# A change to a kernel

A Trainium2 kernel in raw Bass. Each change is traced through the code before it is run; then its result is given, and at the end why.

## The inputs

From the reference program:

~~~python
D_MODEL = 1024
BATCH = 1
SEQ = 512
DEPTH = 1
DEC_BATCH = 8
DEC_SEQ = 8
PAST_LEN = 512
PAGE_SIZE = 128
DA_HEADS = 8
DA_DK = 64
DA_DV = 2 * DA_DK
DA_QK_W = DA_HEADS * 2 * DA_DK
DA_V_W = DA_HEADS * DA_DV
Q_BLOCK = 128
CHUNK = 128
SG_GROUPS = 8
SG_WIDTH = 1024
SG_GDIM = SG_WIDTH // SG_GROUPS
N_MEM = 256
MX_HEADS = 4
MX_DH = 256
MX_W = MX_HEADS * MX_DH
N_BUCKETS = 32
MAX_DISTANCE = 128
N_BRANCH = 3
BR_IN = DA_V_W + SG_WIDTH + MX_W
IN_W = 2 * DA_QK_W + DA_V_W + 2 * SG_WIDTH + MX_W + N_BRANCH * D_MODEL
D_FF = -(-8 * D_MODEL // (3 * 256)) * 256
RMS_EPS = 1e-6
NEG_INF = -1e30
kernel_name = "gated_parallel_diffattn_chunkgmlp_memxattn_step"
_drawn_inputs = setup_inputs
def setup_inputs(seed: int = 0) -> dict:
    key = jax.random.key(seed)
    ks = jax.random.split(key, 32)
    n_pages = PAST_LEN // PAGE_SIZE
    used = DEC_BATCH * n_pages
    n_pool = used + (-(-used // 4))
    f32 = jnp.float32
    def nrm(k, shape, scale=1.0):
        return jax.random.normal(k, shape, f32) * scale
    page_table = jax.random.permutation(ks[7], n_pool)[:used].reshape(DEC_BATCH, n_pages).astype(jnp.int32)
    return {
        "x_prompt": nrm(ks[0], (BATCH, SEQ, D_MODEL)),
        "x_sample": nrm(ks[1], (DEC_BATCH, DEC_SEQ, D_MODEL)),
        "mem_prompt": nrm(ks[2], (BATCH, N_MEM, D_MODEL)),
        "cache_da_k": nrm(ks[3], (DEPTH, n_pool, PAGE_SIZE, DA_HEADS, 2 * DA_DK)),
        "cache_da_v": nrm(ks[4], (DEPTH, n_pool, PAGE_SIZE, DA_HEADS, DA_DV)),
        "cache_mem_k": nrm(ks[5], (DEPTH, DEC_BATCH, N_MEM, MX_HEADS, MX_DH)),
        "cache_mem_v": nrm(ks[6], (DEPTH, DEC_BATCH, N_MEM, MX_HEADS, MX_DH)),
        "page_table": page_table,
        "g_attn": 1.0 + nrm(ks[8], (DEPTH, D_MODEL), 0.05),
        "w_in": nrm(ks[9], (DEPTH, D_MODEL, IN_W), D_MODEL ** -0.5),
        "da_lam": nrm(ks[10], (DEPTH, 4, DA_DK), 0.1),
        "da_subln": 1.0 + nrm(ks[11], (DEPTH, DA_DV), 0.05),
        "rel_bias": nrm(ks[12], (N_BUCKETS, DA_HEADS), 0.5),
        "sg_norm": 1.0 + nrm(ks[13], (DEPTH, SG_WIDTH), 0.05),
        "sg_w": nrm(ks[14], (DEPTH, SG_GROUPS, CHUNK, CHUNK), CHUNK ** -0.5),
        "sg_b": 1.0 + nrm(ks[15], (DEPTH, SG_GROUPS, CHUNK), 0.1),
        "g_mem": 1.0 + nrm(ks[16], (DEPTH, D_MODEL), 0.05),
        "w_mem_kv": nrm(ks[17], (DEPTH, D_MODEL, 2 * MX_W), D_MODEL ** -0.5),
        "w_branch": nrm(ks[18], (DEPTH, BR_IN, D_MODEL), (BR_IN // N_BRANCH) ** -0.5),
        "w_out": nrm(ks[19], (DEPTH, D_MODEL, D_MODEL), D_MODEL ** -0.5),
        "g_ffn": 1.0 + nrm(ks[20], (DEPTH, D_MODEL), 0.05),
        "w_up": nrm(ks[21], (DEPTH, D_MODEL, 2 * D_FF), D_MODEL ** -0.5),
        "w_down": nrm(ks[22], (DEPTH, D_FF, D_MODEL), D_FF ** -0.5),
        "g_final": 1.0 + nrm(ks[23], (D_MODEL,), 0.05),
    }
def setup_inputs(seed=0):
    import zlib
    import numpy as np
    out = dict(_drawn_inputs(seed))
    spreads = {}
    factors = {}
    for name, (base, spread) in spreads.items():
        noise = np.random.default_rng([zlib.crc32(name.encode()), seed]).standard_normal(out[name].shape)
        drawn = base * np.exp(spread * noise) if base else spread * noise
        out[name] = __import__('jax').numpy.asarray(drawn.astype(out[name].dtype))
    for name, factor in factors.items():
        out[name] = (out[name] * factor).astype(out[name].dtype)
    return out
~~~

## The kernel

This version passes the check below. Parts that the changes do not touch are left out, as marked.

~~~python
from contextlib import ExitStack
import concourse.bass as bass
from concourse import mybir
F32 = mybir.dt.float32
F32R = mybir.dt.float32r
I32 = mybir.dt.int32
ALU = mybir.AluOpType
ACT = mybir.ActivationFunctionType
AX = mybir.AxisListType
P = 128
D = 1024
KT = D // P
SEQ = 512
NB, TS = 8, 8
NS = NB * TS
# ... lines 16 to 18 left out
PAST, PAGE = 512, 128
PAGES = PAST // PAGE
KEYS = PAST + TS
# ... lines 22 to 44 left out
def decoder_layer(nc, xT, memT, w_stream, page_table, cache_k, cache_v, mem_k, mem_v, consts,
                  bias_select, params, sg_norm, sg_bias, sg_wT,
                  yT, kT_out, v_out, vs_out, mkT_out, mv_out, vn_out):
    ctx = ExitStack()
    with ctx:
        base = (nc.sbuf_base + 63) // 64 * 64
        top = nc.sbuf_usable_end
        class Region:
            def __init__(self, at):
                self.at = at
            def take(self, name, shape, dtype=F32):
                size = 4
                for n in shape[1:]:
                    size *= n
                t = nc.alloc_sbuf_tensor_at(name, shape, dtype, offset=self.at)
                self.at += (size + 31) // 32 * 32
                assert self.at <= top, (name, self.at, top)
                return t
        whole = Region(base)
        w_raw = whole.take("w_raw", [P, 2, D])
        w_hi = whole.take("w_hi", [P, 2, D], F32R)
        w_lo = whole.take("w_lo", [P, 2, D], F32R)
# ... lines 67 to 69 left out
        pages = whole.take("pages", [1, NB * PAGES], I32)
        lam_w = whole.take("lam_w", [1, 2 * DK + 8])
        diag_at = whole.at
        diag = whole.take("diag", [P, 5, P])
        x_sb = whole.take("x_sb", [P, KT, T])
        h_at = whole.at
        h_hi = whole.take("h_hi", [P, KT, T], F32R)
        h_lo = whole.take("h_lo", [P, KT, T], F32R)
        o_at = whole.at
        o_hi = whole.take("o_hi", [P, KT, T], F32R)
        o_lo = whole.take("o_lo", [P, KT, T], F32R)
        merged_at = whole.at
        merged = whole.take("merged", [P, KT, T])
        z_at = whole.at
        tail = Region(top - 4 * 6 * T - 64)
        tail.at = tail.at // 32 * 32
        tail_at = tail.at
# ... lines 87 to 91 left out
        da = Region(merged_at)
# ... lines 93 to 96 left out
        aT_s = da.take("aT_s", [P, (PAGES + 1) * 64])
        b_sel = Region(da.at).take("b_sel", [BUCKETS + 1, REV])
        masked_s = da.take("masked_s", [64, D])
        o_s = da.take("o_s", [64, 2, DV])
        assert da.at <= z_at
        da = Region(z_at)
        qT = da.take("qT", [P, KT, T])
        kT = da.take("kT", [P, KT, T])
        v_nat = da.take("v_nat", [P, QT + 1, D])
        assert da.at <= tail_at, (da.at, tail_at)
        v_new = Region(tail_at).take("v_new", [P, D])
        turn = scaled
        da = Region(o_at)
# ... lines 110 to 115 stand in the diff
        logit_p = da.take("logit_p", [P, 2, 2, SEQ])
        a_p = da.take("a_p", [P, 2, SEQ])
        aT_p = da.take("aT_p", [P, 2, SEQ])
        o_p = da.take("o_p", [P, 2, SEQ])
        assert da.at <= merged_at
        sg = Region(z_at)
        s_nat = sg.take("s_nat", [P, QT + 1, D])
        s_slot = sg.take("s_slot", [P, 2, QT + 1, P])
        uT = sg.take("uT", [P, KT, T])
        norm_b = sg.take("norm_b", [P, D])
        sgb_b = sg.take("sgb_b", [P, GROUPS, P])
        sg_w = sg.take("sg_w", [P, GROUPS, P])
        sg_ws = Region(diag_at).take("sg_ws", [NS, GROUPS, NS])
        mixed = scaled[:, 0, :]
        assert sg.at <= tail_at, (sg.at, tail_at)
        mx = Region(z_at)
        zmT = mx.take("zmT", [P, KT, T])
        kmT = mx.take("kmT", [P, KT, MEM])
        m_x = Region(mx.at).take("m_x", [P, KT, MEM])
        vm_nat = mx.take("vm_nat", [P, MT, D])
        mx2 = Region(mx.at)
        m_hi = mx.take("m_hi", [P, KT, MEM], F32R)
        m_lo = mx.take("m_lo", [P, KT, MEM], F32R)
        assert mx.at <= tail_at, (mx.at, tail_at)
# ... lines 140 to 144 left out
        mx3 = Region(mx2.at)
        p_m = mx2.take("p_m", [P, QT, MEM])
        pT_m = mx2.take("pT_m", [P, MT, SEQ])
        masked_m = mx3.take("masked_m", [32, D])
        o_m = mx3.take("o_m", [32, 2, MXD])
        assert mx2.at <= tail_at
        mx2 = Region(o_at)
        km_pg = mx2.take("km_pg", [P, 2, KT, MEM])
        vm_pg = mx2.take("vm_pg", [P, 2, MT, D])
        wo = Region(z_at)
        m2_hi = wo.take("m2_hi", [P, KT, T], F32R)
        m2_lo = wo.take("m2_lo", [P, KT, T], F32R)
        assert wo.at <= tail_at
        ff = Region(o_at)
        g_hi = ff.take("g_hi", [P, FT, T], F32R)
        g_lo = ff.take("g_lo", [P, FT, T], F32R)
        assert ff.at <= tail_at, (ff.at, tail_at)
        y_sb = Region(h_at).take("y_sb", [P, KT, T])
# ... lines 163 to 180 left out
        def sem(name):
            return ctx.enter_context(nc.semaphore(name))
# ... lines 183 to 221 left out
        y_ready = sem("y_ready")
        turned = sem("turned")
        nat_done = sem("nat_done")
        o_hi_done = sem("o_hi_done")
        o_lo_done = sem("o_lo_done")
        merged_done = sem("merged_done")
        ffn_hi = sem("ffn_hi")
        ffn_lo = sem("ffn_lo")
        stored = sem("stored")
        vs_stored = sem("vs_stored")
# ... lines 232 to 237 stand in the diff
        s_neg = sem("s_neg")
        s_exp = sem("s_exp")
        s_rc = sem("s_rc")
        s_coef = sem("s_coef")
        s_comb = sem("s_comb")
        s_aT = sem("s_aT")
        s_pv = sem("s_pv")
        s_masked = sem("s_masked")
        s_osum = sem("s_osum")
        s_oss = sem("s_oss")
# ... lines 248 to 251 left out
        s_oout = sem("s_oout")
        p_bias = sems("p_bias")
        p_q = sem("p_q")
# ... lines 255 to 309 left out
        bias_sd = nc.dram_tensor("bias_sd", [HEADS, 2, TS, KEYS], F32, kind="Internal").ap()
        bias_pd = nc.dram_tensor("bias_pd", [HEADS, P, SEQ], F32, kind="Internal").ap()
        def wait(eng, s, value):
            if not isinstance(value, int) or value > 0:
                eng.wait_ge(s, value)
        def settle(eng, i):
            if not isinstance(i, int):
                eng.sem_inc(waits_passed, 1)
# ... lines 318 to 332 left out
        def _(sp):
            def load_w(p, u):
                wait(sp, w_lo_done, p - 1)
                sp.dma_start(w_raw[:, u, :], w_stream[bass.ds(p, 1)].rearrange("a p n -> (a p) n"))\
                    .then_inc(w_loaded[u], 16)
            def stream(start, end):
                with sp.Fori(start // 2, end // 2) as i:
                    for u in range(2):
                        load_w(2 * i + u, u)
            def page_of(b):
                return [sp.value_load(pages[0:1, bass.ds(b * PAGES + j, 1)], min_val=0,
                                      max_val=cache_k.shape[0] - 1) for j in range(PAGES)]
            def key_pages(b, at):
                wait(sp, s_scores, b)
                for j in range(PAGES):
# ... lines 348 to 371 stand in the diff
            sp.dma_start(par[:, :], params).then_inc(cst_loaded, 16)
            sp.dma_start(b_sel[:, :], bias_select).then_inc(cst_loaded, 16)
            for u in range(2):
                load_w(u, u)
            sp.dma_start(pages[:, :], page_table).then_inc(cst_loaded, 16)
            sp.wait_ge(line_ready, 2)
            sp.dma_start(line_d, rel_line[:, :]).then_inc(line_stored, 16)
            sp.wait_ge(line_stored, 16)
            for c in range(2):
                sp.dma_start(bias_sd[:, c], bass.AP(tensor=line_d.tensor, offset=TS - 1,
                                                    ap=[[REV, HEADS], [-1, TS], [1, KEYS]]))\
                    .then_inc(bias_skewed, 16)
            sp.dma_start(bias_pd, bass.AP(tensor=line_d.tensor, offset=KEYS - 1 - (SEQ - P),
                                          ap=[[REV, HEADS], [-1, P], [1, SEQ]])).then_inc(bias_skewed, 16)
            stream(2, FIRST["k"])
            sp.wait_ge(bias_skewed, 48)
            sp.wait_ge(cst_loaded, 64)
            sp.dma_start(bias_s[:, :], bias_sd.rearrange("h c t k -> (h c t) k")).then_inc(bias_s_loaded, 16)
# ... lines 390 to 396 stand in the diff
            load_keys(1)
# ... lines 398 to 408 stand in the diff
            peeled(sp, HEADS // 2, load_bias)
            stream(FIRST["da_branch"] + 2, FIRST["s"])
            sp.wait_ge(o_lo_done, KT)
            sp.wait_ge(stored, 32)
            sp.dma_start(norm_b[:, :], bass.AP(tensor=sg_norm.tensor, offset=0, ap=[[0, P], [1, D]])).then_inc(sg_loaded, 16)
            sp.dma_start(sgb_b[:, :, :], bass.AP(tensor=sg_bias.tensor, offset=0, ap=[[0, P], [P, GROUPS], [1, P]])).then_inc(sg_loaded, 16)
            sp.dma_start(sg_w[:, :, :], sg_wT).then_inc(sg_loaded, 16)
            sp.wait_ge(g_zero, 1)
            for b in range(NB):
                sp.dma_start(sg_ws[b * TS:(b + 1) * TS, :, b * TS:(b + 1) * TS], sg_wT[0:TS, :, 0:TS],
# ... lines 419 to 424 left out
            def load_mem(i):
                for e in range(2):
                    b = 2 * i + e
                    wait(sp, m_scores, b - 1)
                    sp.dma_start(km_pg[:, e], mem_k[bass.ds(b, 1)].rearrange("a p (f m) -> (a p) f m", f=KT))\
                        .then_inc(km_loaded[e], 16)
                    wait(sp, m_pv, b - 1)
                    sp.dma_start(vm_pg[:, e], mem_v[bass.ds(b, 1)].rearrange("a (m p) n -> (a p) m n", p=P))\
# ... lines 433 to 445 left out
        def _(act):
            def split_hi(p, u):
                act.wait_ge(w_loaded[u], 16 * (p // 2 + 1) if isinstance(p, int) else 8 * (p - u) + 16)
# ... lines 449 to 489 left out
            for stage, dst, scale in (("q", qT, DK ** -0.5), ("k", kT, 1.0)):
                with act.Fori(0, 4) as i:
                    for u in range(2):
                        p = FIRST[stage] + 2 * i + u
                        evacuate(p, u, halves(dst[:, bass.ds(2 * i + u, 1), :].rearrange("p a n -> p (a n)")),
# ... lines 495 to 505 left out
            def s_output(b):
                act.wait_ge(s_oT, b + 1)
                nc.scalar.activation(qT[:, :, bass.ds(SEQ + b * TS, TS)],
                                     bank(6)[:, 0:64].rearrange("p (h t) -> p h t", h=HEADS), ACT.Copy,
                                     scale=col(N_SUBG)).then_inc(s_oout, 1)
# ... lines 511 to 514 left out
            def s_body(i):
                for e in range(2):
                    b = 2 * i + e
                    if not isinstance(b, int) or b >= 3:
                        s_output(b - 3)
                    act.wait_ge(s_neg, b + 1)
                    nc.scalar.activation(logit_s[:, e, :], logit_s[:, e, :], ACT.Exp, bias=col(S_NEG),
                                         accum_out=col(S_SUM)).then_inc(s_exp, 1)
                    if not isinstance(b, int) or b >= 2:
                        s_square(b - 2)
            peeled(act, NB // 2, s_body, 2)
            s_output(NB - 3)
# ... lines 527 to 533 stand in the diff
                    m, w = n % 2, (n % 4 + 1) * P
                    act.wait_ge(p_neg, 8 * hp + n + 1)
                    for c in range(2):
                        last = nc.scalar.activation(logit_p[:, m, c, 0:w], logit_p[:, m, c, 0:w], ACT.Exp,
                                                    bias=col(P_NEG + 2 * m + c), accum_out=col(P_SUM + 2 * m + c))
                    last.then_inc(p_exp, 1)
                def turned_probs(n):
                    hp = hp0
                    m, w = n % 2, (n % 4 + 1) * P
                    act.wait_ge(p_turn, 8 * hp + n + 1)
                    wait(act, p_pv, 8 * hp + n - 1)
                    nc.scalar.activation(aT_p[:, m, 0:w], bank(2 + m)[:, 0:w], ACT.Copy).then_inc(p_aT, 1)
                def squares(e, hp):
                    act.wait_ge(p_pv, 8 * hp + 4 * e + 4)
                    for i in range(QT):
                        last = nc.scalar.activation(rms_b[:, i * DV:(i + 1) * DV], bank(e)[:, i * DV:(i + 1) * DV], ACT.Square,
                                                    accum_out=col(P_SS + 4 * e + i))
                    last.then_inc(p_oss, 1)
                def output(e, hp):
                    act.wait_ge(p_oT, 2 * hp + e + 1)
                    nc.scalar.activation(qT[:, bass.ds(2 * hp + e, 1), 0:SEQ].rearrange("p a n -> p (a n)"),
                                         bank(e), ACT.Copy, scale=col(N_SUBG)).then_inc(p_oout, 1)
# ... lines 556 to 574 stand in the diff
            def branch(stage):
                def body(i):
                    p = FIRST[stage] + 2 * i
                    act.wait_ge(acc_free[1], FIRST[stage] // 2 + i)
                    evacuate(p, 0, halves(gate[:, :]), ACT.Sigmoid)
                    split_hi(p + 2, 0)
                    act.wait_ge(mm_done, p + 2)
                    split_hi(p + 3, 1)
                with act.Fori(0, KT) as i:
                    body(i)
# ... lines 585 to 589 left out
            for j in range(QT + 1):
                rows = P if j < QT else NS
                place = s_slot[:, :, :, :].rearrange("p a j d -> p (a j d)") if j == QT else \
                    uT[:, :, :].rearrange("p k n -> p (k n)")[:, j * D:(j + 1) * D]
                last = nc.scalar.activation(place[0:rows, 0:D], s_nat[0:rows, j, :], ACT.Square, accum_out=col(G_SS + j, rows))
            last.then_inc(g_ss, 1)
            act.wait_ge(g_ss, 1)
            with act.Fori(0, 4) as i:
                for u in range(2):
                    p = FIRST["u"] + 2 * i + u
                    evacuate(p, u, halves(uT[:, bass.ds(2 * i + u, 1), :].rearrange("p a n -> p (a n)")),
# ... lines 601 to 610 left out
            def zm_body(i):
                for u in range(2):
                    p = FIRST["zm"] + 2 * i + u
                    evacuate(p, u, halves(zmT[:, bass.ds(2 * i + u, 1), :].rearrange("p a n -> p (a n)")),
# ... lines 615 to 622 left out
            with act.Fori(0, 4) as i:
                for u in range(2):
                    p = FIRST["mk"] + 2 * i + u
                    evacuate(p, u, kmT[:, bass.ds(2 * i + u, 1), :].rearrange("p a n -> p (a n)"), n=1)
                    split_hi(p + 2, u)
            turning("mv", 2 * KT, n=1)
            def m_output(b):
                act.wait_ge(m_oT, b + 1)
                out = zmT[:, :, bass.ds(SEQ + b * TS, TS)].rearrange("p (h f) t -> p f h t", f=2)
# ... lines 632 to 635 left out
            def m_body(i):
                for e in range(2):
# ... lines 638 to 641 left out
                    if not isinstance(i, int):
# ... lines 643 to 649 left out
            def c_output(h):
                act.wait_ge(c_pv, h + 1)
                for f in range(2):
                    last = nc.scalar.activation(zmT[:, bass.ds(2 * h + f, 1), 0:SEQ].rearrange("p a n -> p (a n)"),
                                                bank(f), ACT.Copy)
                last.then_inc(c_oout, 1)
            def c_body(h):
# ... lines 657 to 662 left out
                if not isinstance(h, int):
# ... lines 664 to 677 left out
            def resid_square(n, count):
                wait(act, summed, n + 2 * KT)
                nc.scalar.activation(square[:, :], x_sb[:, bass.ds(n - count, 1), :].rearrange("p a n -> p (a n)"),
# ... lines 681 to 690 left out
            with act.Fori(0, FT) as i:
# ... lines 692 to 698 left out
                nc.scalar.activation(g_hi[:, bass.ds(i, 1), :].rearrange("p a n -> p (a n)"), scaled[:, 0, :],
                                     ACT.Copy).then_inc(ffn_hi, 1)
            def down_body(i):
                for f in range(2):
                    for c in range(3):
                        q = 3 * f + c
                        p = FIRST["down"] + 6 * i + q
                        if isinstance(i, int) and p + 2 >= PANELS:
# ... lines 707 to 716 left out
        def _(dve):
# ... lines 718 to 768 left out
            def turning(stage, nat, count, sampled=True):
                with dve.Fori(0, 4) as i:
                    for u in range(2):
# ... lines 772 to 775 left out
                        last = nc.vector.tensor_copy(nat[:, 0:nt, bass.ds(n * P, P)],
                                                     bank(4 + u)[:, 0:nt * P].rearrange("p (j d) -> p j d", j=nt))
                        if sampled:
                            last = nc.vector.tensor_copy(nat[0:NS, QT, bass.ds(n * P, P)], bank(6 + u)[0:NS, 0:P])
# ... lines 780 to 783 left out
            def s_heads(b):
                dve.wait_ge(s_pv, b + 1)
                nc.vector.tensor_tensor(masked_s[:, :].rearrange("p (h d) -> p h d", h=HEADS),
                                        ps4[0:64, 0:2, :].rearrange("p a (h d) -> p (a h) d", d=DV),
                                        cst[0:64, C_M8:C_M8 + 8].unsqueeze(2).to_broadcast([64, HEADS, DV]),
                                        ALU.mult).then_inc(s_masked, 1)
                dve.wait_ge(s_masked, b + 1)
                nc.vector.tensor_reduce(o_s[:, 0, :], masked_s[:, :].rearrange("p (h d) -> p d h", h=HEADS),
                                        AX.X, ALU.add).then_inc(s_osum, 1)
            def s_norm(b):
                dve.wait_ge(s_orms, b + 1)
                wait(dve, s_oT, b)
                nc.vector.tensor_scalar(o_s[:, 1, :], o_s[:, 0, :], col(S_R, 64), None, ALU.mult)\
                    .then_inc(s_onorm, 1)
            def s_combined(b):
                dve.wait_ge(s_comb, b + 1)
                wait(dve, s_pv, b)
                nc.vector.tensor_copy(aT_s[:, 0:PAGES * 64], bank(2)[:, 0:PAGES * 64])
                nc.vector.tensor_copy(aT_s[0:TS, PAGES * 64:], bank(3)[0:TS, 0:64]).then_inc(s_aT, 1)
            def s_body(i):
                for e in range(2):
                    b = 2 * i + e
                    dve.wait_ge(s_scores, b + 1)
                    wait(dve, s_comb, b - 1)
                    settle(dve, b)
# ... lines 809 to 815 left out
                    if not isinstance(b, int) or b >= 2:
                        s_heads(b - 2)
                    if not isinstance(b, int) or b >= 1:
# ... lines 819 to 821 left out
                    dve.wait_ge(s_rc, b + 1)
                    nc.vector.tensor_scalar(coef_s[:, :], cst[:, C_COMB:C_COMB + 64], col(S_RC), col(N_LAMS),
                                            ALU.mult, ALU.mult).then_inc(s_coef, 1)
                    if not isinstance(b, int) or b >= 2:
                        s_norm(b - 2)
            dve.wait_ge(v_zero, 2)
            dve.wait_ge(bias_s_loaded, 16)
            dve.wait_ge(lam_ready, 4)
            peeled(dve, NB // 2, s_body, 2)
            s_heads(NB - 2)
# ... lines 832 to 838 stand in the diff
                    m, e, w = n % 2, n // 4, (n % 4 + 1) * P
                    dve.wait_ge(p_scores, 8 * hp + n + 1)
                    if n % 4 == 0:
                        dve.wait_ge(p_bias[e], 16 * hp + 16)
                    wait(dve, p_a, 8 * hp + n - 1)
                    settle(dve, hp)
                    for c in range(2):
                        last = nc.vector.tensor_tensor_reduce(
                            out=logit_p[:, m, c, 0:w], in0=bank(4 + 2 * m + c)[:, 0:w],
                            in1=bias_p[:, e, SEQ - w:SEQ], scale=1.0, scalar=NEG, op0=ALU.add, op1=ALU.max,
# ... lines 849 to 853 left out
                def combine(n):
                    hp = hp0
# ... lines 856 to 861 left out
                                            ALU.mult, ALU.mult).then_inc(p_a1, 1)
                    dve.wait_ge(p_a1, 8 * hp + n + 1)
                    nc.vector.scalar_tensor_tensor(a_p[:, m, 0:w], logit_p[:, m, 0, 0:w], col(P_RC + 2 * m),
                                                   a_p[:, m, 0:w], ALU.mult, ALU.add).then_inc(p_a, 1)
                def norm(e, hp):
                    dve.wait_ge(p_orms, 2 * hp + e + 1)
                    nc.vector.tensor_tensor(o_p[:, e, :].rearrange("p (i d) -> p i d", i=QT),
                                            bank(e).rearrange("p (i d) -> p i d", i=QT),
                                            col(P_R + 4 * e, w=4).unsqueeze(2).to_broadcast([P, QT, DV]),
                                            ALU.mult).then_inc(p_onorm, 1)
# ... lines 872 to 888 stand in the diff
                    dve.wait_ge(o_hi_done, count + k + 1)
                    nc.vector.tensor_tensor(o_lo[:, k, :], src[:, k, :], o_hi[:, k, :].bitcast(F32), ALU.subtract)\
                        .then_inc(o_lo_done, 1)
            def branch(stage, first_branch=False):
                with dve.Fori(0, KT) as i:
                    p = FIRST[stage] + 2 * i
                    split_lo(p + 2, 0)
                    split_lo(p + 3, 1)
                    dve.wait_ge(mm_done, p + 2)
                    dve.wait_ge(acc_free[0], FIRST[stage] // 2 + i + 1)
                    into = merged[:, bass.ds(i, 1), :].rearrange("p a n -> p (a n)")
# ... lines 900 to 918 left out
            def gate_mix(n, u):
                dve.wait_ge(g_mix, n + 1)
                dve.wait_ge(acc_free[u], (FIRST["u"] + n) // 2 + 1 if isinstance(n, int)
                            else FIRST["u"] // 2 + (n - u) // 2 + 1)
                wait(dve, g_out, n)
                bias = sgb_b[:, bass.ds(n, 1), :]
# ... lines 925 to 927 left out
                nc.vector.tensor_tensor(mixed[:, SEQ:T].rearrange("p (b t) -> p b t", b=NB),
                                        bank(6 + u)[:, 0:NS].rearrange("p (b t) -> p b t", b=NB),
                                        bias[:, :, 0:TS].to_broadcast([P, NB, TS]), ALU.add).then_inc(g_bias, 1)
                dve.wait_ge(g_bias, n + 1)
                into = uT[:, bass.ds(n, 1), :].rearrange("p a n -> p (a n)")
                nc.vector.tensor_tensor(into, into, mixed[:, :], ALU.mult).then_inc(g_out, 1)
            def u_body(i):
                for u in range(2):
                    split_lo(FIRST["u"] + 2 * i + u + 2, u)
                    if not isinstance(i, int) or u:
# ... lines 938 to 963 left out
            def m_body(i):
                for e in range(2):
# ... lines 966 to 974 left out
                    if not isinstance(i, int) or e:
# ... lines 976 to 997 left out
            with dve.Fori(0, 4) as i:
                for u in range(2):
# ... lines 1000 to 1002 left out
                    into = halves(x_sb[:, bass.ds(2 * i + u, 1), :].rearrange("p a n -> p (a n)"))
# ... lines 1004 to 1006 left out
            with dve.Fori(0, FT) as i:
# ... lines 1008 to 1016 left out
                nc.vector.tensor_tensor(g_lo[:, bass.ds(i, 1), :].rearrange("p a n -> p (a n)"), scaled[:, 0, :],
                                        g_hi[:, bass.ds(i, 1), :].rearrange("p a n -> p (a n)").bitcast(F32),
                                        ALU.subtract).then_inc(ffn_lo, 1)
            def down_body(i):
                for f in range(2):
                    for c in range(3):
                        q = 3 * f + c
                        p = FIRST["down"] + 6 * i + q
                        if isinstance(i, int) and p + 2 >= PANELS:
# ... lines 1026 to 1028 left out
                    into = halves(x_sb[:, bass.ds(2 * i + f, 1), :].rearrange("p a n -> p (a n)"))
# ... lines 1030 to 1039 left out
        def _(pool):
# ... lines 1041 to 1068 left out
            nc.gpsimd.memset(v_new[:, :], 0.0).then_inc(v_zero, 1)
            nc.gpsimd.memset(aT_s[:, PAGES * 64:], 0.0).then_inc(v_zero, 1)
# ... lines 1071 to 1073 left out
            def s_queries(b):
                wait(pool, s_scores, b)
                wait(pool, s_q, 3 * b)
                nc.gpsimd.tensor_copy(k_pg[:, :, PAST:KEYS], kT[:, :, bass.ds(SEQ + b * TS, TS)]).then_inc(s_q, 1)
                for c in range(2):
# ... lines 1079 to 1081 left out
                    nc.gpsimd.tensor_copy(view(q_blk[rows, 0, :], [[P + 2 * TS, HEADS], [1, TS]], c * TS),
                                          qT[rows, :, bass.ds(SEQ + b * TS, TS)]).then_inc(s_q, 1)
# ... lines 1084 to 1087 left out
            pool.dma_start(vs_out, v_nat[0:NS, QT, :]).then_inc(vs_stored, 16)
            pool.dma_start(v_out.rearrange("(j p) n -> p j n", p=P), v_nat[:, 0:QT, :]).then_inc(stored, 16)
            def s_power(b):
                pool.wait_ge(s_oss, b + 1)
                settle(pool, b)
                nc.gpsimd.tensor_scalar(col(S_ST, 64), col(S_SS, 64), 1.0 / DV, EPS, ALU.mult, ALU.add)\
                    .then_inc(s_ost, 1)
                pool.wait_ge(s_ost, b + 1)
                nc.gpsimd.tensor_tensor(col(S_R, 64), col(S_ST, 64), col(N_HALF, 64), ALU.pow).then_inc(s_orms, 1)
            def s_body(b):
                s_queries(b)
                s_power(b - 3)
            s_queries(1)
# ... lines 1101 to 1109 stand in the diff
                    nc.gpsimd.memset(q_z[(1 - c) * DK:(2 - c) * DK, e, c, :], 0.0).then_inc(p_zero, 1)
            def p_queries(hp, e):
                wait(pool, p_scores, 4 * (2 * hp + e - 1))
                for c in range(2):
                    rows = slice(c * DK, (c + 1) * DK)
                    wait(pool, p_q, 4 * hp + 2 * e + c)
                    nc.gpsimd.tensor_copy(q_z[rows, e, c, :],
                                          qT[rows, bass.ds(2 * hp + e, 1), 0:SEQ].rearrange("p a n -> p (a n)"))\
                        .then_inc(p_q, 1)
            def p_power(hp, e, last_pair):
                h = 2 * hp + e
                pool.wait_ge(p_q, 2 * HEADS if last_pair else 4 * hp + 2 * e + 6)
                pool.wait_ge(p_oss, h + 1)
                settle(pool, hp)
                nc.gpsimd.tensor_scalar(col(P_ST, w=4), col(P_SS + 4 * e, w=4), 1.0 / DV, EPS, ALU.mult, ALU.add)\
                    .then_inc(p_ost, 1)
                pool.wait_ge(p_ost, h + 1)
                nc.gpsimd.tensor_tensor(col(P_R + 4 * e, w=4), col(P_ST, w=4), col(N_HALF, w=4), ALU.pow)\
                    .then_inc(p_orms, 1)
            def p_body(hp, last_pair=False):
                for e in range(2):
                    if not last_pair:
                        p_queries(hp + 1, e)
                    p_power(hp, e, last_pair)
# ... lines 1134 to 1139 stand in the diff
            pool.wait_ge(sg_loaded, 48)
            nc.gpsimd.affine_select(out=sg_w[:, :, :], in_=sg_w[:, :, :], compare_op=ALU.is_ge, fill=0.0, base=0,
                                    pattern=[[0, GROUPS], [1, P]], channel_multiplier=-1).then_inc(g_wmask, 1)
            pool.wait_ge(sgs_loaded, 16 * NB)
            nc.gpsimd.affine_select(out=sg_ws[:, :, :], in_=sg_ws[:, :, :], compare_op=ALU.is_ge, fill=0.0, base=0,
                                    pattern=[[0, GROUPS], [1, NS]], channel_multiplier=-1).then_inc(g_wmask, 1)
            pool.wait_ge(g_ss, 1)
            nc.gpsimd.tensor_scalar(col(G_ST, w=5), col(G_SS, w=5), 1.0 / D, EPS, ALU.mult, ALU.add)\
                .then_inc(g_st, 1)
            pool.wait_ge(g_st, 1)
# ... lines 1150 to 1152 left out
            def slots(i):
                for u in range(2):
                    n = 2 * i + u
                    wait(pool, g_mix, n - 1)
                    nc.gpsimd.tensor_copy(s_slot[:, u, 0:QT, :], s_nat[:, 0:QT, bass.ds(n * P, P)])\
                        .then_inc(g_slot, 1)
                    nc.gpsimd.tensor_copy(s_slot[0:NS, u, QT, :], s_nat[0:NS, QT, bass.ds(n * P, P)])\
# ... lines 1160 to 1173 left out
            def m_body(i):
                for e in range(2):
                    b = 2 * i + e
                    wait(pool, m_scores, b - 1)
                    nc.gpsimd.tensor_copy(view(q_mb[:, e, 0, :], [[2 * 32 + TS, MXH], [32, 2], [1, TS]]),
                                          zmT[:, :, bass.ds(SEQ + b * TS, TS)].rearrange("p (h f) t -> p h f t", f=2))\
                        .then_inc(m_q, 1)
            peeled(pool, NB // 2, m_body)
            def c_body(h):
                wait(pool, c_scores, h)
                nc.gpsimd.tensor_copy(q_m[:, :, :], zmT[:, bass.ds(2 * h, 2), 0:SEQ]).then_inc(c_q, 1)
                wait(pool, c_pv, h)
                nc.gpsimd.tensor_copy(v_m[:, :, :], vm_nat[:, :, bass.ds(h * MXD, MXD)]).then_inc(c_v, 1)
# ... lines 1187 to 1205 left out
        def _(pe):
            def panel(p, u, x_hi, x_lo, a=None, nk=KT, k0=0, n=HT, nc_=2, start=True, stop=True):
                a = u if a is None else a
# ... lines 1209 to 1229 left out
            def turn_tile(stage, n, u, count, nt):
                k = (FIRST[stage] + n) // 2 if isinstance(n, int) else FIRST[stage] // 2 + (n - u) // 2
# ... lines 1232 to 1238 left out
            def turning(stage, x_hi, x_lo, count, nt=QT + 1, **kw):
                def body(i):
                    for u in range(2):
                        slot_free(stage, i, u)
                        panel(FIRST[stage] + 2 * i + u, u, x_hi, x_lo, **kw)
                        if not isinstance(i, int) or u:
# ... lines 1245 to 1269 left out
            for half, b in enumerate((7, 3)):
                last = nc.tensor.matmul(bank(b)[0:HEADS, 0:HREV], par[0:BUCKETS + 1, G_REL:G_REL + HEADS],
                                        b_sel[:, half * HREV:(half + 1) * HREV], start=True, stop=True)
# ... lines 1273 to 1284 left out
            def s_score(b):
                pe.wait_ge(k_loaded, 16 * PAGES * (b + 1))
                pe.wait_ge(s_q, 3 * (b + 1))
                wait(pe, s_logit, b)
                for h in range(HEADS):
                    for c in range(2):
                        last = nc.tensor.matmul(acc[0][:, c, 0:HK], q_blk[:, h, :], k_pg[:, h, c * HK:(c + 1) * HK],
                                                start=h == 0, stop=h == HEADS - 1)
                last.then_inc(s_scores, 1)
            def s_combine(b, e):
                pe.wait_ge(s_coef, b + 1)
                wait(pe, s_aT, b)
                for j in range(PAGES):
                    nc.tensor.matmul(bank(2)[:, j * 64:(j + 1) * 64], logit_s[:, e, j * P:(j + 1) * P], coef_s[:, :],
# ... lines 1299 to 1312 stand in the diff
            def s_turn(b):
                pe.wait_ge(s_onorm, b + 1)
                wait(pe, s_oout, b)
                settle(pe, b)
                nc.tensor.transpose(bank(6)[:, 0:64], o_s[:, 1, :], cst[0:64, C_ID:C_ID + 64]).then_inc(s_oT, 1)
            def s_body(i):
                for e in range(2):
                    b = 2 * i + e
                    s_score(b)
                    if not isinstance(b, int) or b >= 3:
                        s_turn(b - 3)
                    if not isinstance(b, int) or b >= 2:
                        s_values(b - 2)
                    if not isinstance(b, int) or b >= 1:
# ... lines 1327 to 1339 stand in the diff
                    m, e, i = n % 2, n // 4, n % 4
                    w = (i + 1) * P
                    pe.wait_ge(p_q, 2 * (2 * hp + e + 1))
                    wait(pe, p_logit, 8 * hp + n - 1)
                    for c in range(2):
                        last = nc.tensor.matmul(bank(4 + 2 * m + c)[:, 0:w], q_z[:, e, c, i * P:(i + 1) * P],
                                                kT[:, bass.ds(2 * hp + e, 1), 0:w].rearrange("p a n -> p (a n)"),
                                                start=True, stop=True)
                    last.then_inc(p_scores, 1)
                def turn_probs(n):
                    hp = hp0
# ... lines 1351 to 1356 left out
                def values(n):
                    hp, n = hp0 + n // 8, n % 8
# ... lines 1359 to 1362 left out
                    for j in range(i + 1):
                        last = nc.tensor.matmul(bank(e)[:, i * DV:(i + 1) * DV], aT_p[:, m, j * P:(j + 1) * P],
                                                v_nat[:, j, bass.ds((2 * hp + e) * DV, DV)],
                                                start=j == 0, stop=j == i)
                    last.then_inc(p_pv, 1)
                def turn_out(e, hp):
                    pe.wait_ge(p_onorm, 2 * hp + e + 1)
                    for i in range(QT):
                        last = nc.tensor.transpose(bank(e)[:, i * P:(i + 1) * P], o_p[:, e, i * DV:(i + 1) * DV], ident)
                    last.then_inc(p_oT, 1)
# ... lines 1373 to 1378 stand in the diff
                        score(n + 2)
                    turn_probs(n)
                    if n > 0 or not first_pair:
# ... lines 1382 to 1388 stand in the diff
                    turn_out(1, hp0)
            pairs(pe, p_body)
            def branch(stage, split):
                def body(i):
                    slot_free(stage, i, 0)
                    panel(FIRST[stage] + 2 * i, 0, h_hi, h_lo)
                    slot_free(stage, i, 1)
                    pe.wait_ge(o_lo_done, split)
                    panel(FIRST[stage] + 2 * i + 1, 1, o_hi, o_lo)
# ... lines 1398 to 1404 left out
            def mix(n, u):
                pe.wait_ge(g_slot, 2 * (n + 1))
                wait(pe, g_bias, n - 1)
                group = bass.ds(n, 1)
# ... lines 1409 to 1414 left out
            def u_body(i):
                for u in range(2):
                    slot_free("u", i, u)
                    panel(FIRST["u"] + 2 * i + u, u, h_hi, h_lo)
                    if not isinstance(i, int) or u:
# ... lines 1420 to 1441 left out
            def m_turn_p(b, e):
                pe.wait_ge(m_p, b + 1)
                wait(pe, m_pT, b)
                settle(pe, b)
# ... lines 1446 to 1449 left out
            def m_values(b, e, i):
# ... lines 1451 to 1453 left out
                for half in range(2):
                    for m in range(MT):
                        last = nc.tensor.matmul(bank(half)[0:32, :], pT_mb[:, e, m * 32:(m + 1) * 32],
                                                vm_pg[:, e, m, half * 512:(half + 1) * 512], start=m == 0, stop=m == 1)
                last.then_inc(m_pv, 1)
            def m_turn_o(b, e):
                pe.wait_ge(m_o, b + 1)
                wait(pe, m_oout, b)
                settle(pe, b)
# ... lines 1463 to 1466 left out
            def m_body(i):
                for e in range(2):
                    b = 2 * i + e
                    m_score(b, e, i)
                    if not isinstance(i, int):
                        m_turn_o(b - 2, e)
                    if not isinstance(i, int) or e:
# ... lines 1474 to 1480 left out
            def c_score(h):
                pe.wait_ge(c_q, h + 1)
                wait(pe, c_exp, h)
                for i in range(QT):
                    for f in range(2):
                        last = nc.tensor.matmul(bank(4 + i // 2)[:, (i % 2) * MEM:(i % 2 + 1) * MEM],
                                                q_m[:, f, i * P:(i + 1) * P],
                                                kmT[:, bass.ds(2 * h + f, 1), :].rearrange("p a n -> p (a n)"),
# ... lines 1489 to 1506 left out
            def c_body(h):
                c_score(h)
                if not isinstance(h, int):
# ... lines 1510 to 1555 left out
def constants():
# ... lines 1557 to 1560 left out
    for h in range(HEADS):
        for m in range(2):
            for t in range(TS):
# ... lines 1564 to 1568 left out
    c[:, C_INVD] = 1.0 / D
    return c
def weight_stream(w_in, w_mem_kv, w_branch, w_out, w_up, w_down):
    import numpy as np
    def panels(w, start=0, n=KT):
        part = w[:, start:start + n * P]
        return part.reshape(KT, P, n, P).transpose(2, 1, 0, 3).reshape(n, P, D)
    def paired(a, b):
        return np.stack([a, b], 1).reshape(2 * a.shape[0], P, D)
    gates = 6 * D
    branches = [paired(panels(w_in, gates + r * D), panels(w_branch[r * D:(r + 1) * D])) for r in range(3)]
    down = w_down.reshape(FT, P, KT, P).transpose(2, 1, 0, 3)
    down = np.concatenate([down, np.zeros((KT, P, 3 * KT - FT, P), w_down.dtype)], 2)
    down = down.reshape(KT, P, 3, D).transpose(0, 2, 1, 3).reshape(3 * KT, P, D)
    return np.ascontiguousarray(np.concatenate([
        panels(w_in, 0, 24), branches[0], panels(w_in, 4 * D), panels(w_in, 3 * D), branches[1],
        panels(w_in, 5 * D), panels(w_mem_kv, 0, 16), branches[2], panels(w_out),
        paired(panels(w_up, 0, FT), panels(w_up, DFF, FT)), down]))
def kernel(x_prompt, x_sample, mem_prompt, cache_da_k, cache_da_v, cache_mem_k, cache_mem_v, page_table,
# ... lines 1588 to 1595 left out
    for at, g in ((G_ATTN, g_attn), (G_MEM, g_mem), (G_FFN, g_ffn), (G_FINAL, g_final)):
        params[:, at:at + KT] = host(g).reshape(KT, P).T
# ... lines 1598 to 1602 left out
    arrays = {
        "xT": np.concatenate([host(x_prompt)[0], host(x_sample).reshape(NS, D)]).T,
# ... lines 1605 to 1609 left out
        "cache_v": host(cache_da_v)[0].reshape(n_pool, PAGE, D),
        "mem_k": host(cache_mem_k)[0].reshape(NB, MEM, KT, P).transpose(0, 3, 2, 1).reshape(NB, P, KT * MEM),
        "mem_v": host(cache_mem_v)[0].reshape(NB, MEM, D),
# ... lines 1613 to 1620 left out
    outputs = {"yT": (D, T), "kT_out": (D, T), "v_out": (SEQ, D), "vs_out": (NS, D), "mkT_out": (D, MEM),
               "mv_out": (MEM, D), "vn_out": (NS, D)}
# ... lines 1623 to 1629 left out
    return (y[0:SEQ].reshape(1, SEQ, D), y[SEQ:T].reshape(NB, TS, D),
            k[0:SEQ].reshape(1, 1, SEQ, HEADS, 2 * DK), got["v_out"].reshape(1, 1, SEQ, HEADS, DV),
            k[SEQ:T].reshape(1, NB, TS, HEADS, 2 * DK), got["vs_out"].reshape(1, NB, TS, HEADS, DV),
            got["mkT_out"].T.reshape(1, 1, MEM, MXH, MXD), got["mv_out"].reshape(1, 1, MEM, MXH, MXD),
            got["vn_out"].reshape(1, NB, TS, D))
~~~

## The check

Each version is built for the chip and then run in the instruction-level simulator with its race detector on. The run must end, and the outputs must be finite and agree with the reference within bounds. A version can fail by a data race, a semaphore race, a deadlock, NaN or inf, wrong values, a read of memory that it has not written, or a refusal by the build. The simulator fills memory that was never written with NaN and refuses most reads of bytes that still belong to an earlier tile. The race detector takes semaphore waits and drains, with what follows from them, as order. Queue order serves between TensorE's matmuls and transposes, except in the row-tile case below; on another engine it does not order a compute instruction's write after an earlier compute instruction's read, whatever the distance. It also counts as data races, when nothing orders them, two engines on one PSUM bank and 32-partition quadrant, reads included; two matmuls from different row tiles of one tiling mode into one bank and quadrant; and two Pool instructions in which different Q7 cores both read or both write the same 16 partitions, the cores being counted from each operand's start partition. A wait on an engine's compute instruction covers its earlier compute instructions. Most reads of SBUF or PSUM bytes last written under another tensor's name are refused, padding included.

## Change 1, to the kernel above

~~~diff
--- before.py
+++ after.py
@@ -110,6 +110,7 @@
         k_pg = da.take("k_pg", [P, HEADS, KEYS])
         v_pg = da.take("v_pg", [P, PAGES, D])
         rel_line = da.take("rel_line", [HEADS, REV])
+        v_late = Region(o_at).take("v_late", [P, PAGES, D])
         da = Region(o_at)
         bias_p = da.take("bias_p", [P, 2, SEQ])
         q_z = da.take("q_z", [P, 2, 2, SEQ])
@@ -232,6 +233,8 @@
         y_stored = sem("y_stored")
         k_loaded = sem("k_loaded")
         v_loaded = sem("v_loaded")
+        v_late_loaded = sem("v_late_loaded")
+        v_new_loaded = sem("v_new_loaded")
         s_q = sem("s_q")
         s_scores = sem("s_scores")
         s_logit = sem("s_logit")
@@ -348,24 +351,21 @@
                     sp.dma_start(k_pg[:, :, j * PAGE:(j + 1) * PAGE],
                                  cache_k[bass.ds(at[j], 1)].rearrange("a p (h n) -> (a p) h n", h=HEADS))\
                         .then_inc(k_loaded, 16)
-            def value_pages(b, at):
-                wait(sp, s_pv, b)
+            def value_pages(at, pg=v_pg, loaded=v_loaded):
                 for j in range(PAGES):
-                    sp.dma_start(v_pg[:, j, :], cache_v[bass.ds(at[j], 1)].rearrange("a p n -> (a p) n"))\
-                        .then_inc(v_loaded, 16)
+                    sp.dma_start(pg[:, j, :], cache_v[bass.ds(at[j], 1)].rearrange("a p n -> (a p) n"))\
+                        .then_inc(loaded, 16)
             def load_new_values(b):
                 if isinstance(b, int):
                     sp.wait_ge(vs_stored, 16)
-                sp.dma_start(v_new[0:TS, :], vs_out[bass.ds(b * TS, TS), :]).then_inc(v_loaded, 16)
+                sp.dma_start(v_new[0:TS, :], vs_out[bass.ds(b * TS, TS), :]).then_inc(v_new_loaded, 16)
             def load_keys(b):
                 key_pages(b, page_of(b))
-            def load_values(b):
-                value_pages(b, page_of(b))
-                load_new_values(b)
             def load_keys_values(bk, bv):
                 at_k, at_v = page_of(bk), page_of(bv)
                 key_pages(bk, at_k)
-                value_pages(bv, at_v)
+                sp.wait_ge(s_pv, bv)
+                value_pages(at_v)
                 load_new_values(bv)
             sp.dma_start(x_sb[:, :, :], xT.rearrange("(k p) n -> p k n", p=P)).then_inc(x_loaded, 16)
             sp.dma_start(cst[:, :], consts).then_inc(cst_loaded, 16)
@@ -390,7 +390,7 @@
             stream(FIRST["k"], FIRST["v"])
             at = page_of(0)
             key_pages(0, at)
-            value_pages(0, at)
+            value_pages(at)
             stream(FIRST["v"], FIRST["da_branch"] + 2)
             sp.wait_ge(v_zero, 1)
             load_new_values(0)
@@ -398,11 +398,18 @@
             load_keys(2)
             with sp.Fori(3, NB) as b:
                 load_keys_values(b, b - 2)
-            load_values(NB - 2)
-            load_values(NB - 1)
-            sp.wait_ge(s_oout, NB)
+            late, last = page_of(NB - 2), page_of(NB - 1)
+            sp.wait_ge(s_scores, NB)
+            value_pages(late, v_late, v_late_loaded)
+            sp.wait_ge(s_pv, NB - 2)
+            load_new_values(NB - 2)
+            value_pages(last)
+            sp.wait_ge(s_pv, NB - 1)
+            load_new_values(NB - 1)
             def load_bias(hp):
                 for e in range(2):
+                    if isinstance(hp, int):
+                        sp.wait_ge(s_pv, NB - 1)
                     wait(sp, p_logit, 4 * (2 * hp + e - 1))
                     sp.dma_start(bias_p[:, e, :], bias_pd[bass.ds(2 * hp + e, 1)].rearrange("a p n -> (a p) n"))\
                         .then_inc(p_bias[e], 16)
@@ -527,7 +534,6 @@
             s_square(NB - 2)
             s_output(NB - 2)
             s_square(NB - 1)
-            s_output(NB - 1)
             def p_body(hp0, last_pair=False):
                 def exps(n):
                     hp, n = hp0 + n // 8, n % 8
@@ -556,19 +562,21 @@
                 first_pair = isinstance(hp0, int) and hp0 == 0
                 if first_pair:
                     exps(0)
+                    s_output(NB - 1)
                 for n in range(8):
                     if n < 7 or not last_pair:
                         exps(n + 1)
                     if n == 1 and not first_pair:
                         squares(1, hp0 - 1)
+                    if n == 0 and not first_pair:
+                        output(0, hp0 - 1)
                     if n == 4 and not first_pair:
                         output(1, hp0 - 1)
                     if n == 5:
                         squares(0, hp0)
-                    if n == 7:
-                        output(0, hp0)
                     turned_probs(n)
                 if last_pair:
+                    output(0, hp0)
                     squares(1, hp0)
                     output(1, hp0)
             pairs(act, p_body)
@@ -832,7 +840,6 @@
             s_combined(NB - 1)
             s_norm(NB - 2)
             s_heads(NB - 1)
-            s_norm(NB - 1)
             def p_body(hp0, last_pair=False):
                 def logits(n):
                     hp, n = hp0 + n // 8, n % 8
@@ -872,17 +879,17 @@
                 first_pair = isinstance(hp0, int) and hp0 == 0
                 if first_pair:
                     logits(0)
+                    s_norm(NB - 1)
                 for n in range(8):
                     if n < 7 or not last_pair:
                         logits(n + 1)
                     combine(n)
                     if n == 2 and not first_pair:
                         norm(1, hp0 - 1)
-                    if n == 5:
+                    if n == 6:
                         norm(0, hp0)
                 if last_pair:
                     norm(1, hp0)
-            dve.wait_ge(s_oout, NB)
             pairs(dve, p_body)
             def o_split(src, count):
                 for k in range(KT):
@@ -1101,9 +1108,9 @@
             s_queries(2)
             with pool.Fori(3, NB) as b:
                 s_body(b)
-            for b in range(NB - 3, NB):
-                s_power(b)
-            pool.wait_ge(s_oout, NB)
+            s_power(NB - 3)
+            s_power(NB - 2)
+            pool.wait_ge(s_pv, NB - 1)
             for e in range(2):
                 for c in range(2):
                     wait(pool, p_zero, 2 * e + c)
@@ -1134,6 +1141,8 @@
             pool.wait_ge(p_zero, 4)
             p_queries(0, 0)
             p_queries(0, 1)
+            pool.wait_ge(p_q, 4)
+            s_power(NB - 1)
             pairs(pool, p_body)
             pool.wait_ge(o_lo_done, KT)
             nc.gpsimd.memset(sg_ws[:, :, :], 0.0).then_inc(g_zero, 1)
@@ -1299,14 +1308,17 @@
                                      start=True, stop=True)
                 nc.tensor.matmul(bank(3)[0:TS, 0:64], logit_s[:, e, PAST:KEYS], coef_s[:, :], start=True, stop=True)\
                     .then_inc(s_comb, 1)
-            def s_values(b):
+            def s_values(b, pg=v_pg, loaded=v_loaded, loads=None):
                 pe.wait_ge(s_aT, b + 1)
-                pe.wait_ge(v_loaded, 16 * (PAGES + 1) * (b + 1))
+                pe.wait_ge(loaded, 16 * PAGES * (b + 1 if loads is None else loads))
                 wait(pe, s_masked, b)
                 for half in range(2):
                     cols = slice(half * 512, (half + 1) * 512)
                     for j in range(PAGES + 1):
-                        v = v_pg[:, j, cols] if j < PAGES else v_new[:, cols]
+                        if half == 0 and j == PAGES:
+                            pe.wait_ge(v_new_loaded, 16 * (b + 1))
+                            settle(pe, b)
+                        v = pg[:, j, cols] if j < PAGES else v_new[:, cols]
                         last = nc.tensor.matmul(bank(4 + half)[0:64, :], aT_s[:, j * 64:(j + 1) * 64], v,
                                                 start=j == 0, stop=j == PAGES)
                 last.then_inc(s_pv, 1)
@@ -1327,13 +1339,12 @@
                         s_combine(b - 1, 1 - e)
             peeled(pe, NB // 2, s_body, 2)
             s_turn(NB - 3)
-            s_values(NB - 2)
+            s_values(NB - 2, v_late, v_late_loaded, 1)
             s_combine(NB - 1, 1)
             s_turn(NB - 2)
-            s_values(NB - 1)
-            s_turn(NB - 1)
-            pe.wait_ge(s_oout, NB)
+            s_values(NB - 1, loads=NB - 1)
             pe.wait_ge(p_zero, 4)
+            pe.wait_ge(s_masked, NB)
             def p_body(hp0, last_pair=False):
                 def score(n):
                     hp, n = hp0 + n // 8, n % 8
@@ -1373,6 +1384,8 @@
                 first_pair = isinstance(hp0, int) and hp0 == 0
                 if first_pair:
                     score(0)
+                    s_turn(NB - 1)
+                    pe.wait_ge(s_oout, NB)
                     score(1)
                 for n in range(8):
                     if n < 6 or not last_pair:
@@ -1382,7 +1395,7 @@
                         values(n - 1)
                     if n == 3 and not first_pair:
                         turn_out(1, hp0 - 1)
-                    if n == 6:
+                    if n == 7:
                         turn_out(0, hp0)
                 if last_pair:
                     values(7)
~~~

### Trace

1. Hunks, in order.
   - Tensors: `v_late` [P, 4, 1024] is added at `o_at`.
   - Semaphores: `v_late_loaded` and `v_new_loaded` are added.
   - SP helpers: `value_pages` loses its own wait and gains a target. `v_new` counts on its own semaphore.
   - SP tail: request 6 goes to `v_late`, request 7 to `v_pg`. `load_bias` waits for `s_pv` at NB-1 instead of `s_oout` at NB.
   - ACT: `s_output(7)` moves after `exps(0)`. `output(0, hp)` moves to trip n=0 of the next pair.
   - DVE: `s_norm(7)` moves after `logits(0)`, `norm(0)` moves from n=5 to n=6, and the `s_oout` wait goes.
   - Pool: the `q_z` memsets wait on `s_pv` 7, and `s_power(7)` follows `p_queries(0, 1)`.
   - PE: `s_values` gets new waits, `s_turn(7)` follows `score(0)`, a `s_masked` wait is added, and `turn_out(0)` moves from n=6 to n=7.

2. Bytes from `o_at`.
   - `k_pg` is 8·520·4 = 16640 and `v_pg` spans 16640 to 33024. `v_late` spans 0 to 16384, so it lies wholly inside `k_pg`.
   - In the p phase `bias_p` is 0–4096, `q_z` 4096–12288, `logit_p` 12288–20480, `a_p` to 24576, `aT_p` to 28672 and `o_p` to 32768.
   - `bias_p` and `q_z` therefore meet `v_late` only, while `logit_p` meets both value buffers. No region grows.

3. Is `k_pg` dead when `v_late` is loaded? `sp.wait_ge(s_scores, NB)` covers `s_score(7)`, the last reader. That score waited for `s_q` 24 and for `k_loaded`, so the Pool tail copy and the key DMAs precede it. All four pages are written before PE reads them under the name `v_late`.

4. Value counts.
   - `v_pg` takes request 0, then loop b=3..7 loads 1..5, then request 7: seven loads, 448. `s_values(7)` waits `16 * PAGES * 7` = 448. Request 5 waits 384.
   - `v_late_loaded` reaches 64 and the wait is 64. A full total is waited for each time.
   - Can a later load fill an earlier count? `value_pages(last)` follows `sp.wait_ge(s_pv, NB - 2)`, hence after `s_values(5)` passed 384 and read `v_pg`. It cannot.
   - `v_new_loaded` counts 0, 1..5, 6, 7. Each load b follows `s_pv` at least b, which is the previous reader. `s_values(b)` waits 16·(b+1) in half 0 before j=4, and half 1 comes later on PE.

5. Could SP and PE block each other? `s_score(7)` needs keys 7, which wait only for `s_scores` 7. It comes before `s_values(5)` in PE order, so the v_late load can start. `s_values(6)` needs `v_late` and v_new 6, gated by `s_pv` 6, which `s_values(5)` gives. `s_values(7)` needs v_new 7, gated by `s_pv` 7. The chain only moves forward.

6. Early writers of the p phase.
   - The bias DMA at hp=0 and the `q_z` memsets both wait `s_pv` 7, after the last `v_late` read. Later bias trips follow on SP.
   - `logits(0)` writes `logit_p` after `p_scores` 1. `score(0)` stands after `s_values(7)` on PE, and a wait covers the earlier instructions there. So `v_pg` is free, as it is for `a_p`, `aT_p` and `o_p`.

7. Pool cores. The memset of rows 64–127 starts at partition 64, so cores 0–3 write what the 128-partition `s_queries` copies wrote with cores 4–7. Is that ordered? `s_pv` 7 follows `s_score(7)`, which waited `s_q` 24, so every query copy is complete. `s_power` uses partitions 0–63 with the same cores as the rows 0–63 memset. `pool.wait_ge(p_q, 4)` orders the first copies before `s_power(7)`.

8. `S_ST` and `S_R` in `s_power(7)`: is the read of `S_R` by `s_norm(6)` over? `s_oss` 8 needs `s_osum` 8 from `s_heads(7)`, which follows `s_norm(6)` on DVE, and that one waited for `s_orms` 7. Both columns are free.

9. PSUM at the border. `score(0)` writes banks 4 and 5, last read by `s_heads(7)`. `pe.wait_ge(s_masked, NB)` is exactly that read. `s_turn(7)` writes bank 6 after `s_oout` 7. `score(1)` writes 6 and 7 after `pe.wait_ge(s_oout, NB)`. Bank 2 for `turn_probs(0)` was freed by `s_aT` 8, waited for in `s_values(7)`.

10. Deadlock at the border. Pool does both `p_queries`, then `s_power(7)`. PE does `score(0)` (p_q 2), then `s_turn(7)`. DVE does `logits(0)`, then `s_norm(7)`. ACT does `exps(0)`, then `s_output(7)`. `s_power(7)` needs `s_square(7)`, which ACT did before the pair body. Score 0, logits 0, norm, turn, output, score 1 has no back edge.

11. Dropped `s_oout` waits on DVE and Pool. `s_output(7)` writes `qT` columns at 568–575, while `p_queries` reads 0–511. The later DVE split waits `o_hi_done`, from ACT after `s_output`. `o_s` lies beyond `merged_at`, not under the p buffers. Whether S_ and P_ columns share numbers is in left-out lines; the names are distinct.

12. Pair body, middle trip hp=1.
    - ACT n=5 `squares(0,1)` waits p_pv 12, `values(3)`, at PE n=4.
    - Pool powers to p_orms 3; DVE n=6 does `logits(7)`, `combine(6)`, `norm(0,1)`.
    - PE n=7: `score(9)` needs p_logit 16, given before the norm. `turn_probs(7)` needs `combine(7)`, which needs `logits(8)` from `score(8)` at PE n=6. `values(6)` follows, then `turn_out(0,1)` on p_onorm 3.
    - ACT next n=0: `exps(1)`, then `output(0,1)` on p_oT 3, already issued by PE.

13. Bank 0 reuse by `values(0)` of the next pair, at PE n=1: the p_oout wait is left out of the print. Its increments keep their order (0,0), (1,0), (0,1) and so on. A value above 2·hp-1 for e=0 would already have blocked the old body, since `output(1, hp-1)` stands at ACT n=4 behind `turned_probs(2)`. `output(0, hp-1)` at n=0 needs only work PE did before, so that wait is met.

14. `P_ST` between `power(hp,0)` and `power(hp,1)`: `squares(1)` waits `values(7)`, which PE issues after `turn_out(0)` and hence after `norm(0)`. `turn_out(0)` at n=7 still precedes `values(7)`, so the order survives. `o_p[:, 0]` is rewritten only after p_pv 8hp+4, past the previous `turn_out(0)`.

15. First and last pair. In the first, no `output(0, -1)` is issued, because of `not first_pair`. In the last, PE ends n=7 with `turn_out(0)`, then `values(7)` and `turn_out(1)`. ACT does `output(0)`, `squares(1)`, `output(1)`. DVE does `norm(0)` at n=6 and `norm(1)` after. Pool's p_q total is 4+12 = 16 = `2 * HEADS`.

16. Weighing: no fault stands. The riskiest access is the early write of `bias_p`, `q_z` and `logit_p` over `v_late`, closed by `sp.wait_ge(s_pv, NB - 1)`, Pool's equal wait and PE order behind `p_scores`. Remaining doubt lies in column aliases and in waits not printed. The forecast is a pass.

Verdict before the run: it passes the check (chance of passing: 85 in 100).

### Result

The version passed the check.

## Why change 1 passed

A near version failed with a semaphore race:

~~~text
SemaphoreRace: SP (I-646) increments semaphore 152:v_loaded from 384 to 400 and is not ordered after PE (I-4781)'s wait for it >= 384, which can be met by SP (I-544) (incremented it to 336), SP (I-549) (incremented it to 352), SP (I-554) (incremented it to 368), SP (I-559) (incremented it to 384) and also by SP (I-549) (incremented it to 352), SP (I-554) (incremented it to 368), SP (I-559) (incremented it to 384) and this update: on hardware the wait may pass after either.
~~~

From that version to this one (the hunks that bear on the fault; 4 others are left out):

~~~diff
--- before.py
+++ after.py
@@ -351,8 +352,8 @@
                                  cache_k[bass.ds(at[j], 1)].rearrange("a p (h n) -> (a p) h n", h=HEADS))\
                         .then_inc(k_loaded, 16)
-            def value_pages(b, at, pg=v_pg):
+            def value_pages(at, pg=v_pg, loaded=v_loaded):
                 for j in range(PAGES):
                     sp.dma_start(pg[:, j, :], cache_v[bass.ds(at[j], 1)].rearrange("a p n -> (a p) n"))\
-                        .then_inc(v_loaded, 16)
+                        .then_inc(loaded, 16)
             def load_new_values(b):
                 if isinstance(b, int):
@@ -365,5 +366,5 @@
                 key_pages(bk, at_k)
                 sp.wait_ge(s_pv, bv)
-                value_pages(bv, at_v)
+                value_pages(at_v)
                 load_new_values(bv)
             sp.dma_start(x_sb[:, :, :], xT.rearrange("(k p) n -> p k n", p=P)).then_inc(x_loaded, 16)
@@ -400,8 +401,8 @@
             late, last = page_of(NB - 2), page_of(NB - 1)
             sp.wait_ge(s_scores, NB)
-            value_pages(NB - 2, late, v_late)
+            value_pages(late, v_late, v_late_loaded)
             sp.wait_ge(s_pv, NB - 2)
             load_new_values(NB - 2)
-            value_pages(NB - 1, last)
+            value_pages(last)
             sp.wait_ge(s_pv, NB - 1)
             load_new_values(NB - 1)
~~~

The easiest place to break was the count that `s_values` waits for. Request 6 is now loaded as soon as `sp.wait_ge(s_scores, NB)` passes, while `s_values(5)` may still be waiting for request 5's pages.

In the near version those early pages went to `v_late` but incremented `v_loaded`. Request 5's four loads bring it to 336, 352, 368 and 384, and PE (I-4781) waits for 384, which is 16·4·6 and so `s_values(5)`. SP (I-646) takes it from 384 to 400. It is likely the first page of request 6, since only `s_scores` gated it. The message's rule is that the wait could be met with 400's increment standing in for one of request 5's. The Trainium skill's page "DMA: Bandwidth & Descriptors" says the same of two DMAs in flight on one semaphore: the full count can be reached before the earlier data has landed.

Here `value_pages(late, v_late, v_late_loaded)` takes those four increments elsewhere, to 64. The next increment of `v_loaded` is `value_pages(last)`, behind `sp.wait_ge(s_pv, NB - 2)`. The value 6 comes from `s_values(5)`, after its wait for 384. Seven loads make 448, and `s_values(NB - 1, loads=NB - 1)` waits for 16·4·7 = 448.

On a chip. No chip run of this version is shown, and a pass in the simulator leaves that open.

The trace in hindsight. The forecast was right. Step 4 decided it: it recounts 384, 448 and 64, and asks whether a later load can fill an earlier count, which is the near version's fault. Step 7 is right about the cores: the 128-partition `s_queries` copy writes `k_pg`, whose bytes `q_z` overlaps, so the memset of rows 64–127 does meet bytes that cores 4–7 wrote. The order it gives through `s_pv` and `s_q` holds. Step 13 rested on an unprinted `p_oout` wait, step 11 on unprinted column numbers, and step 9 partly on the unprinted tail of `turn_probs`. The pass settles these doubts for the checker only.

To carry over. When a load is moved ahead of the consumer wait that used to gate it, check whether its increment can stand in for an earlier load's in a pending wait on the same semaphore, even if it fills a different buffer.
